# A change to a kernel

A Trainium2 kernel in raw Bass. Each change is traced through the code before it is run; then its result is given, and at the end why.

## The inputs

From the reference program:

~~~python
D_MODEL = 1024
BATCH = 1
SEQ = 512
DEPTH = 1
DEC_BATCH = 8
DEC_SEQ = 1
PAST_LEN = 2048
PAGE_SIZE = 128
HEAD_DIM = 64
N_HEADS = 8
N_KV_HEADS = 2
GROUP = N_HEADS // N_KV_HEADS
ATTN_WIDTH = N_HEADS * HEAD_DIM
KV_WIDTH = N_KV_HEADS * HEAD_DIM
POOL_WIDTH = D_MODEL - ATTN_WIDTH
POOL_WINDOWS = (2, 4, 8, 16)
POOL_GROUP = POOL_WIDTH // len(POOL_WINDOWS)
POOL_BUF = max(POOL_WINDOWS) - 1
IN_WIDTH = ATTN_WIDTH + 2 * KV_WIDTH + POOL_WIDTH
WINDOW = 128
ATTN_BLOCK = 128
N_BUCKETS = 32
MAX_EXACT = 16
REL_MAX_DIST = 128
N_EXPERTS = 32
TOP_K = 4
D_FF = D_MODEL
SWIGLU_LIMIT = 7.0
SWIGLU_ALPHA = 1.702
MOE_BLOCK = 128
EPS = 1e-6
NEG_INF = -1e30
kernel_name = "hybrid_swa_pool_moe_adaln_step"
_drawn_inputs = setup_inputs
def setup_inputs(seed: int = 0) -> dict:
    key = jax.random.key(seed)
    ks = jax.random.split(key, 26)
    def nrm(k, shape, scale):
        return jax.random.normal(k, shape, jnp.float32) * scale
    W_BUF = min(WINDOW, PAST_LEN)
    D = D_MODEL
    return {
        'x_prompt': nrm(ks[0], (BATCH, SEQ, D), 1.0),
        'x_sample': nrm(ks[1], (DEC_BATCH, DEC_SEQ, D), 1.0),
        'cache_k': nrm(ks[2], (DEPTH, DEC_BATCH, W_BUF, N_KV_HEADS, HEAD_DIM), 1.0),
        'cache_v': nrm(ks[3], (DEPTH, DEC_BATCH, W_BUF, N_KV_HEADS, HEAD_DIM), 1.0),
        'state_pool': nrm(ks[4], (DEPTH, DEC_BATCH, POOL_BUF, POOL_WIDTH), 1.0),
        'c_prompt': nrm(ks[5], (BATCH, D), 1.0),
        'c_sample': nrm(ks[6], (DEC_BATCH, D), 1.0),
        'rel_bias': nrm(ks[7], (N_BUCKETS, N_HEADS), 0.5),
        'norm_mix': 1.0 + nrm(ks[8], (DEPTH, D), 0.1),
        'w_ada': nrm(ks[9], (DEPTH, D, 6 * D), D ** -0.5),
        'b_ada': nrm(ks[10], (DEPTH, 6 * D), 0.02),
        'w_in': nrm(ks[11], (DEPTH, D, IN_WIDTH), D ** -0.5),
        'q_norm': 1.0 + nrm(ks[12], (DEPTH, HEAD_DIM), 0.1),
        'k_norm': 1.0 + nrm(ks[13], (DEPTH, HEAD_DIM), 0.1),
        'sinks': nrm(ks[14], (DEPTH, N_HEADS), 1.0),
        'w_pool': nrm(ks[15], (DEPTH, len(POOL_WINDOWS), POOL_GROUP, POOL_GROUP), POOL_GROUP ** -0.5),
        'pool_scale': 0.5 + nrm(ks[16], (DEPTH, POOL_WIDTH), 0.1),
        'w_out': nrm(ks[17], (DEPTH, D, D), D ** -0.5),
        'norm_ffn': 1.0 + nrm(ks[18], (DEPTH, D), 0.1),
        'w_router': nrm(ks[19], (DEPTH, D, N_EXPERTS), D ** -0.5),
        'b_router': nrm(ks[20], (DEPTH, N_EXPERTS), 0.01),
        'w1': nrm(ks[21], (DEPTH, N_EXPERTS, D, 2 * D_FF), D ** -0.5),
        'b1': nrm(ks[22], (DEPTH, N_EXPERTS, 2 * D_FF), 0.01),
        'w2': nrm(ks[23], (DEPTH, N_EXPERTS, D_FF, D), D_FF ** -0.5),
        'b2': nrm(ks[24], (DEPTH, N_EXPERTS, D), 0.01),
    }
def setup_inputs(seed=0):
    import zlib
    import numpy as np
    out = dict(_drawn_inputs(seed))
    spreads = {}
    factors = {'b1': 8.0, 'b2': 8.0}
    for name, (base, spread) in spreads.items():
        noise = np.random.default_rng([zlib.crc32(name.encode()), seed]).standard_normal(out[name].shape)
        drawn = base * np.exp(spread * noise) if base else spread * noise
        out[name] = __import__('jax').numpy.asarray(drawn.astype(out[name].dtype))
    for name, factor in factors.items():
        out[name] = (out[name] * factor).astype(out[name].dtype)
    return out
~~~

## The kernel

This version passes the check below. Parts that the changes do not touch are left out, as marked.

~~~python
from contextlib import ExitStack
import numpy as np
import concourse.bass as bass
from concourse import mybir
from concourse.alu_op_type import AluOpType as ALU
ACT = mybir.ActivationFunctionType
AX_X = mybir.AxisListType.X
F32, F32R, BF16, I32, U32 = (mybir.dt.float32, mybir.dt.float32r, mybir.dt.bfloat16, mybir.dt.int32,
                             mybir.dt.uint32)
P = 128
D = 1024
SEQ, NS = 512, 8
TOK = SEQ + NS
# ... lines 14 to 18 left out
NE, TOPK, DFF = 32, 4, 1024
LIMIT, ALPHA, EPS, NEG = 7.0, 1.702, 1e-6, -1e30
TP = SEQ // P
TT = TP + 1
ROWS = [P] * TP + [NS]
TURN = [0, 1, 2, TP, 3]
KC = D // P
LINE = 3 * P - 1
UNITS, W1_UNITS = 12, 8
BIAS_BUFS = 3
RING = 13
ADA_SLOTS, ADA_MORE = 3, 3
ORDER = "CCBBCBDDADDBBCCDADCBDDADCBCBCBDD"
PINNED = 2
SPLIT = "AB"
CAP = {"A": 256, "B": 128, "C": 64, "D": 32}
ROWS_PER = {"A": 1, "B": 1, "C": 2, "D": 4}
HALVES = {"A": 4, "B": 2, "C": 1, "D": 1}
RANKED = list(range(PINNED)) + sorted(range(PINNED, NE), key=lambda p: "ABCD".index(ORDER[p]))
RANK_CAP = [CAP[ORDER[p]] for p in RANKED]
EXTRAS = 24
FAR = 4096
C_KEY, C_RANK, C_NO, C_SLOT = 0, NE, 2 * NE, 3 * NE
N_ROWS = 3 * NE + 256
# ... lines 43 to 48 left out
HB = counted([HALVES[c] for c in ORDER])
SB = counted([HALVES[c] if c in SPLIT else 0 for c in ORDER])
BB = counted([2 if c == "A" else 1 for c in ORDER])
GATHERED = [16 * sum(2 if c == "A" else 1 for c in ORDER[p % 2:p + 1:2]) for p in range(NE)]
def pe_order():
    units = []
# ... lines 55 to 61 stand in the diff
EARLY = [(1, u) for u in range(1, 5)]
LOADS = [(0, u) for u in range(UNITS)] + [unit for unit in pe_order() if unit[0] and unit not in EARLY]
FREED = [unit for unit in pe_order() if unit not in EARLY]
SLOT = {unit: n for n, unit in enumerate(LOADS[:RING])}
for after, unit in zip(FREED, LOADS[RING:]):
    SLOT[unit] = SLOT[after]
ALL_USED = NE * UNITS
SPLIT_UNITS = [unit for unit in pe_order() if ORDER[unit[0]] in SPLIT]
NTH = {unit: n for n, unit in enumerate(SPLIT_UNITS)}
HI = 4
def unit_dmas(p, u):
    return 2 if u < W1_UNITS and ORDER[p] == "A" else 1
def arrivals():
    total, at = [0] * RING, {}
    for unit in LOADS:
        total[SLOT[unit]] += 16 * unit_dmas(*unit)
# ... lines 78 to 83 stand in the diff
    return o["y_prompt"][0, t * P:(t + 1) * P, :] if t < TP else o["y_sample"].rearrange("b t d -> (b t) d")
class Record:
    pass
def build(nc, i, o):
    m = Record()
    m.i, m.o = i, o
    with ExitStack() as ctx:
        def sem(name):
            return ctx.enter_context(nc.semaphore(name))
        m.sem = sem
        def dram(name, shape, dt):
            return nc.dram_tensor(name, shape, dt).ap()
        base = (nc.sbuf_base + 63) // 64 * 64
        size = {F32: 4, F32R: 4, BF16: 2, I32: 4, U32: 4}
        def at(name, shape, dt, offset):
            return nc.alloc_sbuf_tensor_at(name, shape, dt, offset=offset)
        kept = [base]
        def small(name, shape, dt=F32):
# ... lines 102 to 108 stand in the diff
        m.found = small("found", [P, NE, TT, 5], BF16)
        m.cnt = small("cnt", [P, NE])
# ... lines 111 to 138 left out
        def ot(name, shape, dt=F32):
            t = at(name, shape, dt, over[0])
            over[0] += (int(np.prod(shape[1:])) * size[dt] + 31) // 32 * 32
            assert over[0] <= kept_end
            return t
        raw0 = (kept_end + 63) // 64 * 64
        SLOT_B = 2048 * 4
# ... lines 146 to 155 left out
        m.sp = at("sp", [NS * BUF, PW], F32, s3 + 2048)
# ... lines 157 to 231 left out
        e_at = [raw0 + RING * SLOT_B]
        def et(name, shape, dt=F32):
            t = at(name, shape, dt, e_at[0])
            e_at[0] += (int(np.prod(shape[1:])) * size[dt] + 31) // 32 * 32
            return t
# ... lines 237 to 239 left out
        m.ost = et("ost", [P, D])
        m.bt = et("bt", [12, BIAS_BUFS, 512], F32R)
        e_at[0] = max(e_at[0], H0 + 45696)
        m.sel = et("sel_sb", [12, 9, P], F32R)
        m.sel_row = et("sel_row", [12, 6], F32R)
        m.rows = et("rows_sb", [P, N_ROWS])
        m.offs = et("offs_sb", [P, 3])
        assert e_at[0] <= r0
        x0 = e_at[0]
# ... lines 249 to 252 left out
        aT0 = e_at[0]
        hi0, xTl0, aTl0 = raw0 + RING * SLOT_B, x0 + 3 * KC * P * 4, aT0 + 2 * KC * P * 4
# ... lines 255 to 264 left out
        m.slot_raw = ot("slot_raw", [P, 2])
        m.slot_tok = ot("slot_tok", [P, 6, 2], I32)
        m.slot_gate = ot("slot_gate", [P, 6, 2])
# ... lines 268 to 270 left out
        m.part = ot("part", [P, NE])
# ... lines 272 to 274 left out
        m.zero_e = ot("zero_e", [P, NE])
        m.ex = ot("ex", [P, NE])
        m.base = ot("base", [P, EXTRAS])
        m.eid = ot("eid", [P, NE + EXTRAS + 1], I32)
        m.warm = ot("warm", [P, 1])
# ... lines 280 to 291 stand in the diff
        m.modd = dram("modd", [4, 9, D], F32)
        m.bd = dram("bd", [NE, 12, 512], F32R)
        m.raw_in = [sem(f"raw_in{u}") for u in range(RING)]
        m.early_in = sem("early_in")
        m.x1_out, m.x1_last = sem("x1_out"), sem("x1_last")
# ... lines 297 to 300 left out
def head(nc, m):
    i, o, bank, sem = m.i, m.o, m.bank, m.sem
# ... lines 303 to 449 left out
    def tok(t):
        return slice(t * P, t * P + ROWS[t])
# ... lines 452 to 471 left out
    with nc.Block() as block:
        @block.sync
        def _(sp):
# ... lines 475 to 479 left out
            def load_ada(n):
                c, half = n // 2, n % 2
# ... lines 482 to 559 left out
        def _(gp):
            gp.memset(m.ident[:], 0.0).then_inc(s.pad_ready, 1)
            gp.wait_ge(s.pad_ready, 1)
            gp.affine_select(out=m.ident[:], in_=m.ident[:], compare_op=ALU.not_equal, fill=1.0, base=0,
                             pattern=[[-1, P]], channel_multiplier=1).then_inc(s.ident_ready, 1)
# ... lines 565 to 610 left out
            rows = m.bd.rearrange("e (s l) c -> e s l c", l=2)
# ... lines 612 to 662 left out
            gp.affine_select(out=m.tri[:], in_=m.tri[:], compare_op=ALU.is_ge, fill=0.0, base=0,
                             pattern=[[1, P]], channel_multiplier=-1).then_inc(s.r_init, 1)
            gp.wait_ge(s.r_init, 3)
            gp.iota(m.iota_e[:], pattern=[[1, NE]], base=0, channel_multiplier=0,
                    allow_small_or_imprecise_dtypes=True).then_inc(s.r_init, 1)
            gp.wait_ge(s.r_init, 4)
            gp.iota(m.tok_no[:], pattern=[[0, TT]], base=0, channel_multiplier=1,
                    allow_small_or_imprecise_dtypes=True).then_inc(s.r_init, 1)
# ... lines 671 to 894 left out
        def _(v):
# ... lines 896 to 1113 left out
            def place():
# ... lines 1115 to 1122 left out
            def mixed(t):
# ... lines 1124 to 1132 left out
                for a in range(parts):
                    cs = slice(D // parts * a, D // parts * (a + 1))
                    out = bank[4 + 2 * (t % 2) + a][0:R, :] if t < TP else bank[3][32 * a:32 * a + R, 256:512]
                    done = v.tensor_tensor(m.h2[0:R, n % 2, cs], out, gm[0:R, cs], ALU.mult)
# ... lines 1137 to 1172 left out
        def _(pe):
# ... lines 1174 to 1182 left out
            def ada(n):
                c, half = n // 2, n % 2
# ... lines 1185 to 1296 left out
            def score(t, banks=range(4)):
# ... lines 1298 to 1300 left out
                for j in banks:
# ... lines 1302 to 1310 left out
                    half = slice(64 * odd, 64 * odd + 64)
# ... lines 1312 to 1499 left out
def experts(nc, m):
    bank, i, o = m.bank, m.i, m.o
    sem = m.sem
    unit_used, gu_free = sem("unit_used"), sem("gu_free")
    gmin_ready, silu_ready, act_ready = sem("gmin_ready"), sem("silu_ready"), sem("act_ready")
    ta_tr, a_ev, tx_tr, x_ev = sem("ta_tr"), sem("a_ev"), sem("tx_tr"), sem("x_ev")
    al_done, xl_done, mid_used, hi_done, lo_done = (sem(n) for n in ("al_done", "xl_done", "mid_used", "hi_done",
                                                                     "lo_done"))
    idx_step = sem("idx_step")
    xg_in = [sem("xg_in_even"), sem("xg_in_odd")]
    idx_ready, pc_ready = sem("idx_ready"), sem("pc_ready")
    oh_ready, i_done = sem("oh_ready"), sem("i_done")
    bias_in = [sem(f"b12_in{n}") for n in range(BIAS_BUFS)]
    bias_used, out_ev, scat_done = sem("b12_used"), sem("out_ev"), sem("scat_done")
# ... lines 1514 to 1528 stand in the diff
        extra = eng.value_load(m.eid[0:1, NE + EXTRAS:NE + EXTRAS + 1], min_val=0, max_val=EXTRAS)
        with eng.Fori(0, EXTRAS // 4) as four:
            with eng.If(four * 4 < extra):
                with eng.Fori(0, 4) as q:
                    with eng.If(four * 4 + q < extra):
# ... lines 1534 to 1550 left out
    def out_rows(p, b):
        c = ORDER[p]
        if p == NE - 1:
            return m.gu[:, 1, 0:D // ROWS_PER[c]]
        if b:
            return m.gu[:, 1:3, :].rearrange("p a n -> p (a n)")
        return m.ost[:, 0:D // ROWS_PER[c]]
# ... lines 1558 to 1564 left out
    with nc.Block() as block:
        @block.sync
        def _(sp):
            m.load_unit(sp, 1, *EARLY[1])
            sp.wait_ge(m.x1_last, 2 * 16)
# ... lines 1570 to 1572 left out
            for n in range(UNITS + 1, len(LOADS)):
# ... lines 1574 to 1576 left out
                if p >= PINNED and not u:
                    e[p] = sp.value_load(m.eid[0:1, p:p + 1], min_val=0, max_val=NE - 1)
# ... lines 1579 to 1614 stand in the diff
            def load_bias(e, buf):
                gp.dma_start(m.bt[:, buf, :], m.bd[ds(e), :, :].rearrange("e r c -> (e r) c")).then_inc(bias_in[buf], 16)
# ... lines 1617 to 1633 left out
            def gather(p):
# ... lines 1635 to 1638 left out
                if p >= 2:
                    gp.wait_ge(tx_tr, HB[p - 1])
                for b in range(blocks(ORDER[p])):
                    gp.indirect_dma_start(m.xg[p % 2][:, b, 0:D // n], None, h2d_of[n],
                                          bass.IndirectOffsetOnAxis(ap=m.slot_tok[:, p % 6, b:b + 1], axis=0),
                                          bounds_check=limit[n], oob_is_err=False).then_inc(xg_in[p % 2], 16)
            def scatter(p):
                n = ROWS_PER[ORDER[p]]
                for b in range(blocks(ORDER[p])):
                    k = BB[p] + b
                    gp.wait_ge(out_ev, k + 1)
                    if k:
                        gp.wait_ge(scat_done, 16 * k)
                    gp.indirect_dma_start(yd_of[n],
                                          bass.IndirectOffsetOnAxis(ap=m.slot_tok[:, p % 6, b:b + 1], axis=0),
                                          out_rows(p, b), None, bounds_check=limit[n], oob_is_err=False,
                                          compute_op=ALU.add).then_inc(scat_done, 16)
# ... lines 1656 to 1667 left out
                pick_static(p)
            gp.wait_ge(xg_init, 3)
# ... lines 1670 to 1679 stand in the diff
                gp.sem_inc(gathers, 1)
                load_bias(e, 0)
                gp.wait_ge(i_done, x + (NE + 1))
                gp.tensor_copy(m.bcol[:], m.base[:, ds(x)]).then_inc(pc_ready, 1)
                copy_columns(e, 0)
                gp.wait_ge(idx_ready, x + (NE + 1))
                gp.wait_ge(tx_tr, x * 2 + HB[NE])
                gp.sem_inc(gathers, 1)
# ... lines 1688 to 1705 stand in the diff
                k, n = x_place(c, g)
                to = (m.xTh if split else m.xT)[buf]
                act.wait_ge(tx_tr, before + g + 1)
                nc.scalar.copy(to[:, k:k + n, :].rearrange("p k n -> p (k n)"), bank[6][:, 0:n * P]).then_inc(x_ev, 1)
            def take_act(c, h, before, split):
                k, n = act_place(c, h)
                to = m.aTh if split else m.aT
                act.wait_ge(ta_tr, before + h + 1)
                nc.scalar.activation(to[:, k:k + n, :].rearrange("p k n -> p (k n)"), bank[7][:, 0:n * P],
                                     ACT.Copy, scale=1.0 / ALPHA).then_inc(a_ev, 1)
            def swish(c, h, before):
                gate = gate_up(c, h)[2]
                act.wait_ge(gmin_ready, before + h + 1)
                nc.scalar.activation(gate, gate, ACT.Silu, scale=ALPHA).then_inc(silu_ready, 1)
            def gated(p):
                if p < 0:
                    return
                c = ORDER[p]
                act.wait_ge(unit_used, USED[p, UNITS - 1])
                for b in range(blocks(c)):
                    k = BB[p] + b
                    if k and not b and p < NE - 1:
                        act.wait_ge(scat_done, 16 * k)
                    outs = out_banks(c, b)
                    for n, src in enumerate(outs):
                        w = src.shape[-1]
                        done = nc.scalar.activation(out_rows(p, b)[:, n * w:(n + 1) * w], src, ACT.Copy,
                                                    scale=m.slot_gate[:, p % 6, b:b + 1])
                    done.then_inc(out_ev, 1)
            high_count = [0]
            def high_to(place):
                while high_count[0] < len(SPLIT_UNITS) and USED[SPLIT_UNITS[high_count[0]]] <= place:
                    n = high_count[0]
                    slot = SLOT[SPLIT_UNITS[n]]
                    act.wait_ge(m.raw_in[slot], ARRIVED[SPLIT_UNITS[n]])
                    for h in range(2):
                        if not n + h:
                            act.wait_ge(unit_used, USED[EARLY[-1]])
                        if n >= 2:
                            act.wait_ge(*((unit_used, USED[SPLIT_UNITS[n - 2]]) if h else (mid_used, n - 1)))
# ... lines 1746 to 1751 left out
            def last_act(p, n):
                if p >= 0:
                    c = ORDER[p]
                    h = (2 if c == "A" else 0) + n
                    if h < HALVES[c]:
                        take_act(c, h, HB[p], c in SPLIT)
# ... lines 1758 to 1760 left out
            for p in range(NE):
                c = ORDER[p]
                if c == "A":
# ... lines 1764 to 1775 left out
                    take_act(c, 1, HB[p], True)
                    high_to(USED[p, 6] + 2)
                    static_x(p + 1, 0)
                    high_to(USED[p, 7] + 2)
# ... lines 1780 to 1785 stand in the diff
                last_act(p - 1, 1)
                for g in range(4):
                    high_to(USED[p, 4 + g] + 2)
                    static_x(p + 1, g)
                for h in range(HALVES[c]):
                    swish(c, h, HB[p])
                if p:
                    high_to(USED[p - 1, UNITS - 1] + 2)
                    gated(p - 1)
            last_act(NE - 1, 0)
            last_act(NE - 1, 1)
            gated(NE - 1)
            def one(x):
                for g in range(2):
                    take_x("B", g, 0, x * 2 + HB[NE], False)
                for h in range(2):
                    swish("B", h, x * 2 + HB[NE])
# ... lines 1803 to 1813 stand in the diff
        def _(v):
            steps = [0]
            def step(ins):
                ins.then_inc(rank_step, 1)
# ... lines 1818 to 1821 left out
            def one_hot(p):
# ... lines 1823 to 1831 left out
                if parts == 1:
                    v.tensor_tensor(m.oh[:, :, 0:n], at.unsqueeze(2).to_broadcast([P, TT, n]),
                                    slot.unsqueeze(1).to_broadcast([P, TT, n]), ALU.is_equal).then_inc(oh_ready, 1)
                else:
                    shape = [P, TT, parts, n]
                    v.tensor_tensor(m.oh[:, :, 0:P].rearrange("p t (q n) -> p t q n", q=parts),
                                    at.unsqueeze(2).unsqueeze(3).to_broadcast(shape),
                                    slot.unsqueeze(1).unsqueeze(2).to_broadcast(shape),
                                    ALU.is_equal).then_inc(oh_ready, 1)
            def indices(p):
# ... lines 1842 to 1845 left out
                v.wait_ge(i_done, p + 2 if p else 1)
# ... lines 1847 to 1852 stand in the diff
                if count > 1:
                    v.tensor_reduce(m.slot_gate[:, buf, 0:b], found[:, :, 2:5], AX_X, ALU.add)
# ... lines 1855 to 1860 stand in the diff
                v.tensor_scalar(gate, g, LIMIT, None, ALU.min).then_inc(gmin_ready, 1)
                v.wait_ge(ta_tr, before + first)
                v.tensor_scalar(up, u, LIMIT, -LIMIT, ALU.min, ALU.max).then_inc(gu_free, 1)
            def glu(c, h, before):
                _, _, gate, up = gate_up(c, h)
                v.wait_ge(gu_free, before + h + 1)
                v.wait_ge(silu_ready, before + h + 1)
                v.scalar_tensor_tensor(up, up, 1.0, gate, ALU.add, ALU.mult).then_inc(act_ready, 1)
            def swiglu(p, first, place):
                c = ORDER[p]
                v.wait_ge(unit_used, place)
                if p >= 2 and ORDER[p - 2] == "A" and c in "AB":
                    v.wait_ge(scat_done, 16 * BB[p - 1])
                if c in SPLIT:
                    limit(c, first, HB[p], first)
                    low_to(place + 2)
                    limit(c, first + 1, HB[p], first)
                    glu(c, first, HB[p])
                    glu(c, first + 1, HB[p])
                else:
                    limit(c, 0, HB[p], 0)
                    low_to(place + 2)
                    glu(c, 0, HB[p])
            low_count = [0]
            def low_to(place):
                while low_count[0] < len(SPLIT_UNITS) and USED[SPLIT_UNITS[low_count[0]]] <= place:
                    n = low_count[0]
                    slot = SLOT[SPLIT_UNITS[n]]
                    for h in range(2):
                        half = slice(h * D, (h + 1) * D)
                        v.wait_ge(hi_done, 2 * n + h + 1)
                        v.tensor_tensor(m.rawr[slot][:, half], m.raw[:, slot, half],
                                        m.hi[:, (2 * n + h) % HI, :].bitcast(F32), ALU.subtract).then_inc(lo_done, 1)
                    low_count[0] += 1
# ... lines 1895 to 1908 left out
            def last_act(p, n):
                low_act(p, (2 if ORDER[p] == "A" else 0) + n)
# ... lines 1911 to 1963 left out
            v.tensor_reduce(m.slot_gate[:, 0, 0:1], bank[6][:, 8:11].unsqueeze(1), AX_X, ALU.add).then_inc(gates_ready, 1)
# ... lines 1965 to 1971 left out
            for p in range(NE):
                c = ORDER[p]
                if c == "A":
# ... lines 1975 to 1984 left out
                    low_to(USED[p, 4] + 2)
                    low_act(p, 0)
                    low_to(USED[p, 5] + 2)
                    low_act(p, 1)
# ... lines 1989 to 1994 stand in the diff
                indices(p + 2)
                low_to(USED[p, 3] + 1)
                last_act(p - 1, 1)
                low_to(USED[p, 4] + 1)
                for g in range(4):
                    low_to(USED[p, 4 + g] + 1)
                    low_x(p + 1, g)
                    if not g:
                        one_hot(p + 3)
# ... lines 2004 to 2035 stand in the diff
            def mm(out, lhsT, rhs, start=False, stop=False):
                return nc.tensor.matmul(out, lhsT, rhs, start=start, stop=stop, skip_group_check=True)
# ... lines 2038 to 2043 left out
            def find_slots(p):
                if p < NE:
                    pe.wait_ge(oh_ready, p + 1)
                    if p > 1:
                        pe.wait_ge(x_ev, HB[p - 1])
                        pe.wait_ge(xl_done, SB[p - 1])
                    find(ORDER[p], m.pb[:, p % 4] if p else m.found[:, 0], 5 if p else 2)
            def turn_x(c, g, xg):
# ... lines 2052 to 2055 left out
                last.then_inc(tx_tr, 1)
            def turn_rows(p, g):
                if p < NE and g < HALVES[ORDER[p]]:
# ... lines 2059 to 2061 left out
                    else:
                        pe.wait_ge(x_ev, HB[p] + g)
# ... lines 2064 to 2167 left out
            def up_static(p, u):
                if ORDER[p] in SPLIT:
                    split_unit(p, u)
                elif (p, u) in EARLY:
                    pe.wait_ge(m.early_in, len(EARLY) * 16)
                    up_unit(ORDER[p], u, m.early[p, u][:], m.xT[p % 2])
                else:
                    slot = SLOT[p, u]
                    pe.wait_ge(m.raw_in[slot], ARRIVED[p, u])
                    up_unit(ORDER[p], u, m.raw[:, slot, :], m.xT[p % 2])
            def down(p):
                c = ORDER[p]
                pe.wait_ge(a_ev, HB[p + 1])
                pe.wait_ge(al_done, SB[p + 1])
                if p:
                    pe.wait_ge(out_ev, BB[p])
                down_bias(c, m.bt[:, p % BIAS_BUFS, :])
                for u in range(W1_UNITS, UNITS):
                    if c in SPLIT:
                        split_unit(p, u)
                    else:
                        slot = SLOT[p, u]
                        pe.wait_ge(m.raw_in[slot], ARRIVED[p, u])
                        down_unit(c, u, slot)
            def turn_last_act(p, n):
                if p >= 0:
                    c = ORDER[p]
                    h = (2 if c == "A" else 0) + n
                    if h < HALVES[c]:
                        turn_act(c, h, HB[p], SB[p] + (h if c in SPLIT else 0))
# ... lines 2198 to 2210 left out
            for p in range(NE):
                c = ORDER[p]
                pe.wait_ge(bias_in[p % BIAS_BUFS], 16 * (p // BIAS_BUFS + 1))
                if p:
                    pe.wait_ge(gu_free, HB[p])
                if p >= 2 and ORDER[p - 2] == "A" and c in "AB":
                    pe.wait_ge(out_ev, BB[p - 1])
                bias = m.bt[:, p % BIAS_BUFS, :]
                up_bias(c, 0, bias)
                pe.wait_ge(x_ev, HB[p + 1])
                pe.wait_ge(xl_done, SB[p + 1])
                if c == "A":
# ... lines 2223 to 2230 left out
                    pe.wait_ge(gu_free, HB[p] + 2)
                    up_bias(c, 1, bias)
                    up_static(p, 4)
                    turn_act(c, 0, HB[p], SB[p])
                    up_static(p, 5)
                    turn_act(c, 1, HB[p], SB[p] + 1)
                    up_static(p, 6)
# ... lines 2238 to 2243 stand in the diff
                        turn_last_act(p - 1, 0)
                    if u == 3:
                        turn_last_act(p - 1, 1)
                    if u == 2:
                        find_slots(p + 2)
                    if u >= 4:
                        turn_rows(p + 1, u - 4)
# ... lines 2251 to 2259 stand in the diff
                pe.wait_ge(idx_ready, x + (NE + 1))
                pe.wait_ge(xg_in[0], x * 16 + (GATHERED[NE - 2] + 16))
                turn_x("B", 0, m.xg[0])
                pe.wait_ge(x_ev, x * 2 + (HB[NE] + 1))
                turn_x("B", 1, m.xg[0])
                pe.wait_ge(x_ev, x * 2 + (HB[NE] + 2))
                pe.wait_ge(bias_in[0], x * 16 + 16 * (-(-NE // BIAS_BUFS) + 1))
                pe.wait_ge(gu_free, x * 2 + HB[NE])
                pe.wait_ge(out_ev, x + BB[NE])
# ... lines 2269 to 2272 left out
                for h in range(2):
                    turn_act("B", h, x * 2 + HB[NE], SB[NE])
                pe.wait_ge(a_ev, x * 2 + (HB[NE] + 2))
                down_bias("B", m.bt[:, 0, :])
# ... lines 2277 to 2282 stand in the diff
        ("new_v_prompt", (1, 1, P, NKV, HD)), ("new_pool_prompt", (1, 1, BUF, PW)),
        ("new_k_sample", (1, NS, P, NKV, HD)), ("new_v_sample", (1, NS, P, NKV, HD)),
# ... lines 2285 to 2289 left out
def constants():
# ... lines 2291 to 2301 left out
    rows = np.zeros((1, N_ROWS), np.float32)
# ... lines 2303 to 2315 left out
        for half in range(2):
# ... lines 2317 to 2324 left out
def kernel(**inputs):
# ... lines 2326 to 2328 left out
    arrays, ins, outs = {}, {}, {}
    for name, a in {**inputs, **constants()}.items():
        a = np.ascontiguousarray(a)
        arrays[f"in_{name}"] = a
        ins[name] = nc.dram_tensor(f"in_{name}", a.shape, mybir.dt.from_np(a.dtype), kind="ExternalInput").ap()
    for name, shape in OUTS:
        outs[name] = nc.dram_tensor(f"out_{name}", shape, F32, kind="ExternalOutput").ap()
# ... lines 2336 to 2338 left out
~~~

## The check

Each version is built for the chip and then run in the instruction-level simulator with its race detector on. The run must end, and the outputs must be finite and agree with the reference within bounds. A version can fail by a data race, a semaphore race, a deadlock, NaN or inf, wrong values, a read of memory that it has not written, or a refusal by the build. The simulator fills memory that was never written with NaN and refuses most reads of bytes that still belong to an earlier tile.

## Change 1, to the kernel above

~~~diff
--- before.py
+++ after.py
@@ -55,7 +55,7 @@
     for p in range(NE + 1):
         up = [(p, u) for u in range(W1_UNITS)] if p < NE else []
         down = [(p - 1, u) for u in range(W1_UNITS, UNITS)] if p else []
-        cut = 4 if p < NE and ORDER[p] == "A" else W1_UNITS
+        cut = 0 if p == NE - 1 else 4 if p < NE and ORDER[p] == "A" else W1_UNITS
         units += up[:cut] + down + up[cut:]
     return units
 USED = {unit: n + 1 for n, unit in enumerate(pe_order())}
@@ -78,6 +78,10 @@
         at[unit] = total[SLOT[unit]]
     return at, total
 ARRIVED, SLOT_TOTAL = arrivals()
+LAST_A = max(p for p in range(NE) if ORDER[p] == "A")
+LAST_SPLIT = max(p for p in range(NE) if ORDER[p] in SPLIT)
+assert all(ORDER[p] in "CD" for p in range(LAST_A + 2, NE, 2)) and ORDER[-2:] == "DD" and LAST_SPLIT < NE - 2
+X_PASS = 27
 def ds(i, n=1):
     return bass.ds(i, n)
 def y_rows(o, t):
@@ -102,7 +106,8 @@
             t = at(name, shape, dt, kept[0])
             kept[0] += (int(np.prod(shape[1:])) * size[dt] + 31) // 32 * 32
             return t
-        m.bank = [ctx.enter_context(nc.psum_tensor(f"bank{b}", [P, 512], F32)) for b in range(8)]
+        m.psum = ctx.enter_context(nc.psum_tensor("banks", [P, 8, 512], F32))
+        m.bank = [m.psum[:, b, :] for b in range(8)]
         m.ident = small("ident", [P, P])
         m.eps = small("eps", [P, 1])
         m.posm = small("posm", [P, NE, TT])
@@ -280,12 +285,20 @@
         m.cmp = at("cmp", [P, NE, NE], F32, aT0)
         m.behind = at("behind", [P, EXTRAS, NE], F32, x0 + KC * P * 4)
         m.begun = at("begun", [P, EXTRAS, NE], F32, aT0 + 4096)
-        m.yf = at("yf", [P, TP, D], F32, raw0)
-        m.yfs = at("yfs", [D // NS // 2, P], F32, raw0 + TP * 4096)
-        m.xf = at("xf", [P, TP, D], F32, raw0 + RING * SLOT_B)
-        m.gf = at("gf", [P, D], F32, x0 + 3 * KC * P * 4)
-        m.xfs = at("xfs", [D // NS // 2, P], F32, x0 + 5 * KC * P * 4)
-        m.gfs = at("gfs", [D // NS // 2, P], F32, x0 + 5 * KC * P * 4 + P * 4)
+        ROW_B = D * 4
+        xg0 = hi0 + HI * ROW_B
+        m.yf = at("yf", [P, TP, D], F32, hi0)
+        m.xf = [at(f"xf{n}", [P, D], F32, place)
+                for n, place in enumerate((xg0 + ROW_B, x0 + ROW_B, xTl0, xTl0 + ROW_B))]
+        m.gf = at("gf", [P, D], F32, aT0 + ROW_B)
+        m.xfs = at("xfs", [P, 256], F32, aTl0 + ROW_B)
+        m.gfs = at("gfs", [P, 256], F32, aTl0 + ROW_B + 1024)
+        m.yfs = at("yfs", [P, 256], F32, aTl0 + ROW_B + 2048)
+        m.ostg = at("ostg", [P, D], F32, xTl0 + 2 * ROW_B)
+        m.g_d = at("g_d", [P, 256], F32, aTl0 + ROW_B + 3072)
+        m.of_tok = ot("of_tok", [P, TOK])
+        m.tokens = et("tokens", [P, TOK])
+        assert e_at[0] <= nc.sbuf_usable_end
         m.h2d = dram("h2d", [TOK, D], F32)
         m.yd = dram("yd", [TOK, D], F32)
         m.skew = dram("skew", [NH, P * LINE], F32)
@@ -1514,15 +1527,20 @@
     xg_init, warmed = sem("xg_init"), sem("warmed")
     eid_ready, extra_ready, rank_step, gates_ready = (sem(n) for n in ("eid_ready", "extra_ready", "rank_step",
                                                                        "gates_ready"))
-    summed, gathers, stores = sem("summed"), sem("gathers"), sem("stores")
-    gf_in, f_scaled, f_added, f_ready, f_out = (sem(n) for n in ("gf_in", "f_scaled", "f_added", "f_ready", "f_out"))
+    gathers = sem("gathers")
+    gf_in, f_step, g_step, f_added, f_ready, f_out = (sem(n) for n in ("gf_in", "f_step", "g_step", "f_added", "f_ready",
+                                                                       "f_out"))
     y_in = [sem(f"y_in{t}") for t in range(TT)]
+    tokens_ready, tok_ready, scaled, combined = (sem(n) for n in ("tokens_ready", "tok_ready", "scaled", "combined"))
     yd_of = {n: m.yd.rearrange("t (h c) -> (t h) c", h=n) if n > 1 else m.yd for n in (1, 2, 4)}
     h2d_of = {n: m.h2d.rearrange("t (h c) -> (t h) c", h=n) if n > 1 else m.h2d for n in (1, 2, 4)}
+    GF_ALL = (TP + 1 + 8) * 16
     def tok(t):
         return slice(t * P, t * P + ROWS[t])
-    def by_64(rows):
-        return rows.rearrange("t (a c) -> (t a) c", c=P)
+    def quarter(rows, q):
+        return rows[:, 256 * q:256 * q + 256]
+    def in_quarter(tile, q):
+        return tile[32 * q:32 * q + NS, :]
     def blocks(c):
         return 2 if c == "A" else 1
     def extras(eng, body):
@@ -1579,36 +1597,31 @@
                 if n >= RING:
                     sp.wait_ge(unit_used, USED[FREED[n - RING]])
                 m.load_unit(sp, e[p], p, u)
+                if (p, u) == (X_PASS, 0):
+                    sp.wait_ge(unit_used, USED[LAST_A, UNITS - 1])
+                    sp.wait_ge(m.x1_out, 3 * 16)
+                    sp.wait_ge(m.x1_last, 2 * 16)
+                    for t in range(TP):
+                        sp.dma_start(m.xf[t][:], y_rows(o, t)).then_inc(gf_in, 16)
+                    sp.dma_start(m.gf[:], m.modd[3, NS:NS + 1, :].to_broadcast([P, D])).then_inc(gf_in, 16)
+                    for q in range(4):
+                        sp.dma_start(in_quarter(m.xfs, q), quarter(y_rows(o, TP), q)).then_inc(gf_in, 16)
+                        sp.dma_start(in_quarter(m.gfs, q), quarter(m.modd[3, 0:NS, :], q)).then_inc(gf_in, 16)
             def load_extra(x):
                 ex = sp.value_load(m.eid[0:1, ds(x + NE)], min_val=0, max_val=NE - 1)
                 for u in range(UNITS):
                     sp.wait_ge(unit_used, x * UNITS + (ALL_USED + u + 1 - UNITS))
                     m.load_unit(sp, ex, 0, u)
-            sp.wait_ge(unit_used, USED[SPLIT_UNITS[-1]])
-            sp.dma_start(m.gf[:], m.modd[3, NS:NS + 1, :].to_broadcast([P, D])).then_inc(gf_in, 16)
-            sp.dma_start(m.gfs[:], by_64(m.modd[3, 0:NS, :])).then_inc(gf_in, 16)
-            sp.wait_ge(m.x1_out, 3 * 16)
-            sp.wait_ge(m.x1_last, 2 * 16)
-            for t in range(TP):
-                sp.dma_start(m.xf[:, t, :], y_rows(o, t)).then_inc(gf_in, 16)
-            sp.dma_start(m.xfs[:], by_64(y_rows(o, TP))).then_inc(gf_in, 16)
             sp.wait_ge(extra_ready, 1)
             sp.wait_ge(unit_used, ALL_USED)
             extra = extras(sp, load_extra)
-            sp.wait_ge(unit_used, extra * UNITS + ALL_USED)
-            sp.wait_ge(summed, 1)
             for t in range(TP):
-                sp.dma_start(m.yf[:, t, :], m.yd[tok(t), :]).then_inc(y_in[t], 16)
-            sp.dma_start(m.yfs[:], by_64(m.yd[tok(TP), :])).then_inc(y_in[TP], 16)
-            for t in range(TP):
-                if t == 1:
-                    sp.wait_ge(f_added, 1)
-                else:
-                    sp.wait_ge(f_ready, max(t, 1))
-                sp.dma_start(y_rows(o, t), m.yf[:, t, :]).then_inc(f_out, 16)
-            sp.wait_ge(f_ready, TP)
-            sp.dma_start(by_64(y_rows(o, TP)), m.yfs[:]).then_inc(f_out, 16)
-            sp.wait_ge(f_out, TT * 16)
+                sp.wait_ge(f_ready, extra * TT + (t + 1))
+                sp.dma_start(y_rows(o, t), m.xf[t][:]).then_inc(f_out, 16)
+            sp.wait_ge(f_ready, extra * TT + TT)
+            for q in range(4):
+                sp.dma_start(quarter(y_rows(o, TP), q), in_quarter(m.xfs, q)).then_inc(f_out, 16)
+            sp.wait_ge(f_out, (TP + 4) * 16)
         @block.gpsimd
         def _(gp):
             limit = {n: gp.to_reg(TOK * n - 1) for n in (1, 2, 4)}
@@ -1670,10 +1683,23 @@
             for p in range(NE + 2):
                 if p:
                     bias(p + 1)
-                if p >= 2:
+                if p >= 2 and p - 2 < NE - 1:
                     scatter(p - 2)
                 pick_static(p + 4)
                 gather(p + 2)
+                if p == 3:
+                    gp.iota(m.tokens[:], pattern=[[1, TOK]], base=-FAR, channel_multiplier=0,
+                            allow_small_or_imprecise_dtypes=True).then_inc(tokens_ready, 1)
+            gp.wait_ge(scat_done, 16 * BB[NE - 1])
+            for t in (TP - 1, *range(TP - 1)):
+                gp.dma_start(m.yf[:, t, :], m.yd[tok(t), :]).then_inc(y_in[t], 16)
+            for q in range(4):
+                gp.dma_start(in_quarter(m.yfs, q), quarter(m.yd[tok(TP), :], q)).then_inc(y_in[TP], 16)
+            gp.wait_ge(gf_in, GF_ALL)
+            gp.wait_ge(y_in[TP - 1], 16)
+            gp.tensor_tensor(m.yf[:, TP - 1, :], m.yf[:, TP - 1, :], m.gf[:], ALU.mult).then_inc(g_step, 1)
+            gp.wait_ge(g_step, 1)
+            gp.tensor_tensor(m.xf[TP - 1][:], m.xf[TP - 1][:], m.yf[:, TP - 1, :], ALU.add).then_inc(g_step, 1)
             def one(x):
                 e = gp.value_load(m.eid[0:1, ds(x + NE)], min_val=0, max_val=NE - 1)
                 gp.wait_ge(bias_used, x + NE)
@@ -1688,18 +1714,8 @@
                 gp.indirect_dma_start(m.xg[0][:, 0, :], None, m.h2d,
                                       bass.IndirectOffsetOnAxis(ap=m.slot_tok[:, 0, 0:1], axis=0),
                                       bounds_check=limit[1], oob_is_err=False).then_inc(xg_in[0], 16)
-                gp.wait_ge(out_ev, x + (BB[NE] + 1))
-                gp.sem_inc(stores, 1)
-                gp.indirect_dma_start(m.yd, bass.IndirectOffsetOnAxis(ap=m.slot_tok[:, 0, 0:1], axis=0),
-                                      m.ost[:], None, bounds_check=limit[1], oob_is_err=False,
-                                      compute_op=ALU.add).then_inc(scat_done, 16)
-                gp.wait_ge(scat_done, x * 16 + 16 * (BB[NE] + 1))
-            gp.wait_ge(scat_done, 16 * BB[NE])
             gp.wait_ge(extra_ready, 1)
             extras(gp, one)
-            gp.sem_inc(summed, 1)
-            gp.wait_ge(f_scaled, 2)
-            gp.tensor_tensor(m.yf[:, 1, :], m.yf[:, 1, :], m.xf[:, 1, :], ALU.add).then_inc(f_added, 1)
         @block.scalar
         def _(act):
             def take_x(c, g, buf, before, split):
@@ -1780,6 +1796,11 @@
                     for h in range(2, 4):
                         swish(c, h, HB[p])
                     continue
+                if p == NE - 1:
+                    last_act(p - 1, 0)
+                    gated(p - 1)
+                    swish(c, 0, HB[p])
+                    continue
                 high_to(USED[p, 1] + 2)
                 last_act(p - 1, 0)
                 high_to(USED[p, 3] + 2)
@@ -1803,11 +1824,12 @@
                 for h in range(2):
                     take_act("B", h, x * 2 + HB[NE], False)
                 act.wait_ge(unit_used, x * UNITS + (ALL_USED + UNITS))
-                act.wait_ge(scat_done, x * 16 + 16 * BB[NE])
+                act.wait_ge(combined, x * TT + TT)
                 for n, src in enumerate(out_banks("B", 0)):
                     done = nc.scalar.activation(m.ost[:, n * 512:(n + 1) * 512], src, ACT.Copy,
                                                 scale=m.slot_gate[:, 0, 0:1])
                 done.then_inc(out_ev, 1)
+            act.wait_ge(scat_done, 16 * BB[NE - 1])
             act.wait_ge(extra_ready, 1)
             extras(act, one)
         @block.vector
@@ -1847,6 +1869,9 @@
                 if p >= 6:
                     v.wait_ge(scat_done, 16 * BB[p - 5])
                 slots(n, b, p % 6, p + 1)
+                if p == NE - 1:
+                    v.wait_ge(tokens_ready, 1)
+                    rows_of_tokens()
             def slots(n, b, buf, count):
                 found = bank[6][:, 0:5 * b].rearrange("p (b w) -> p b w", w=5)
                 v.tensor_reduce(m.slot_raw[:, 0:b], found[:, :, 0:2], AX_X, ALU.add).then_inc(idx_step, 1)
@@ -1855,6 +1880,24 @@
                 v.wait_ge(idx_step, count)
                 v.tensor_scalar(m.slot_tok[:, buf, 0:b], m.slot_raw[:, 0:b], float(n),
                                 m.offs[:, n // 2:n // 2 + 1], ALU.mult, ALU.add).then_inc(idx_ready, 1)
+            f_count = [0]
+            def f_next(ins):
+                ins.then_inc(f_step, 1)
+                f_count[0] += 1
+                v.wait_ge(f_step, f_count[0])
+            def rows_of_tokens():
+                v.tensor_scalar(m.of_tok[:], m.tokens[:], m.slot_raw[:, 0:1], None, ALU.is_equal).then_inc(tok_ready, 1)
+            def final_rows(n, t):
+                v.wait_ge(combined, n + 1)
+                if t == TP:
+                    v.tensor_tensor(m.yfs[0:96 + NS, :], m.bank[4 * (n % 2)][0:96 + NS, 0:256], m.gfs[0:96 + NS, :],
+                                    ALU.mult).then_inc(f_step, 1)
+                    v.wait_ge(f_step, f_count[0] + 1)
+                    v.tensor_tensor(m.xfs[0:96 + NS, :], m.xfs[0:96 + NS, :], m.yfs[0:96 + NS, :],
+                                    ALU.add).then_inc(f_ready, 1)
+                    return
+                rows = m.xf[t][:].rearrange("p (q c) -> p q c", c=256)
+                v.tensor_tensor(rows, rows, m.psum[:, 4 * (n % 2):4 * (n % 2) + 4, 0:256], ALU.add).then_inc(f_ready, 1)
             def limit(c, h, before, first):
                 g, u, gate, up = gate_up(c, h)
                 v.wait_ge(act_ready, before + first)
@@ -1989,6 +2032,15 @@
                     low_to(USED[p, 7] + 1)
                     swiglu(p, 2, USED[p, 7])
                     continue
+                if p == NE - 1:
+                    low_to(ALL_USED)
+                    v.wait_ge(gf_in, GF_ALL)
+                    for q in range(4):
+                        part = slice(32 * q, 32 * q + 32)
+                        copied = v.tensor_copy(m.g_d[part, :], m.gf[part, 256 * q:256 * q + 256])
+                    f_next(copied)
+                    swiglu(p, 0, USED[p, 7])
+                    continue
                 low_to(USED[p, 1] + 2)
                 last_act(p - 1, 0)
                 low_to(USED[p, 2] + 1)
@@ -2004,32 +2056,55 @@
                 swiglu(p, 0, USED[p, 7])
                 if p == ORDER.index("A") - 2:
                     extra_passes()
-            low_to(ALL_USED)
-            last_act(NE - 1, 0)
-            last_act(NE - 1, 1)
+            for t in range(TP - 1):
+                v.wait_ge(y_in[t], 16)
+                f_next(v.tensor_tensor(m.yf[:, t, :], m.yf[:, t, :], m.gf[:], ALU.mult))
+                f_next(v.tensor_tensor(m.xf[t][:], m.xf[t][:], m.yf[:, t, :], ALU.add))
+            v.wait_ge(y_in[TP], 4 * 16)
+            whole = slice(0, 96 + NS)
+            f_next(v.tensor_tensor(m.yfs[whole, :], m.yfs[whole, :], m.gfs[whole, :], ALU.mult))
+            f_next(v.tensor_tensor(m.xfs[whole, :], m.xfs[whole, :], m.yfs[whole, :], ALU.add))
+            v.wait_ge(unit_used, ALL_USED)
+            v.scalar_tensor_tensor(m.ostg[:, 0:256], bank[4][:, 0:256], m.slot_gate[:, (NE - 1) % 6, 0:1], m.g_d[:],
+                                   ALU.mult, ALU.mult).then_inc(scaled, 1)
+            v.wait_ge(g_step, 2)
+            for n, t in enumerate(range(TT)):
+                final_rows(n, t)
             def one(x):
                 v.wait_ge(pc_ready, x * 3 + (2 * NE + 1))
                 v.scalar_tensor_tensor(m.oh[:, :, 0:P], m.pcol[:, 0, :].unsqueeze(2).to_broadcast([P, TT, P]), m.bcol[:, 0:1],
                                        row(C_SLOT, P).unsqueeze(1).to_broadcast([P, TT, P]), ALU.subtract,
                                        ALU.is_equal).then_inc(oh_ready, 1)
                 v.wait_ge(i_done, x + (NE + 2))
-                v.wait_ge(scat_done, x * 16 + 16 * BB[NE])
+                v.wait_ge(tx_tr, x * 2 + HB[NE])
                 slots(1, 1, 0, x + (NE + 1))
+                v.wait_ge(combined, x * TT + TT)
+                rows_of_tokens()
                 v.wait_ge(unit_used, x * UNITS + (ALL_USED + W1_UNITS))
                 for h in range(2):
                     limit("B", h, x * 2 + HB[NE], 0)
                 for h in range(2):
                     glu("B", h, x * 2 + HB[NE])
+                v.wait_ge(unit_used, x * UNITS + (ALL_USED + UNITS))
+                for n in range(2):
+                    half = slice(512 * n, 512 * n + 512)
+                    done = v.scalar_tensor_tensor(m.ostg[:, half], bank[4 + n][:], m.slot_gate[:, 0, 0:1], m.gf[:, half],
+                                                  ALU.mult, ALU.mult)
+                done.then_inc(scaled, 1)
+                v.wait_ge(f_ready, x * TT + TT)
+                for n, t in enumerate(range(TT)):
+                    v.wait_ge(combined, x * TT + (TT + n + 1))
+                    if t == TP:
+                        v.tensor_tensor(m.yfs[whole, :], bank[4 * (n % 2)][whole, 0:256], m.gfs[whole, :],
+                                        ALU.mult).then_inc(f_step, 1)
+                        v.wait_ge(f_step, x + (f_count[0] + 2))
+                        v.tensor_tensor(m.xfs[whole, :], m.xfs[whole, :], m.yfs[whole, :], ALU.add).then_inc(f_ready, 1)
+                        continue
+                    rows = m.xf[t][:].rearrange("p (h c) -> p h c", c=512)
+                    v.tensor_tensor(rows, rows, m.psum[:, 4 * (n % 2):4 * (n % 2) + 2, :], ALU.add).then_inc(f_ready, 1)
+            v.wait_ge(scat_done, 16 * BB[NE - 1])
             v.wait_ge(extra_ready, 1)
             extras(v, one)
-            v.wait_ge(gf_in, 16 * (2 + TT))
-            for t in range(TT):
-                y, x, g = (m.yf[:, t, :], m.xf[:, t, :], m.gf[:]) if t < TP else (m.yfs[:], m.xfs[:], m.gfs[:])
-                v.wait_ge(y_in[t], 16)
-                v.tensor_tensor(y, y, g, ALU.mult).then_inc(f_scaled, 1)
-                if t != 1:
-                    v.wait_ge(f_scaled, t + 1)
-                    v.tensor_tensor(y, y, x, ALU.add).then_inc(f_ready, 1)
         @block.tensor
         def _(pe):
             tr = nc.tensor.transpose
@@ -2238,6 +2313,12 @@
                     turn_rows(p + 1, 0)
                     up_static(p, 7)
                     continue
+                if p == NE - 1:
+                    turn_last_act(p - 1, 0)
+                    down(p - 1)
+                    for u in range(W1_UNITS):
+                        up_static(p, u)
+                    continue
                 for u in range(W1_UNITS):
                     up_static(p, u)
                     if u == 1:
@@ -2251,9 +2332,33 @@
                 if p:
                     down(p - 1)
             turn_last_act(NE - 1, 0)
-            turn_last_act(NE - 1, 1)
             down(NE - 1)
+            def combine(before, quarters):
+                for n, t in enumerate(range(TT)):
+                    b = 4 * (n % 2)
+                    if n >= 2:
+                        pe.wait_ge(f_ready, before + (n - 1))
+                    for q in range(4):
+                        part, cols = (slice(32 * q, 32 * q + 32), slice(0, 256)) if quarters else (
+                            slice(0, P), slice(256 * q, 256 * q + 256))
+                        to = m.of_tok[part, tok(t)]
+                        if t == TP:
+                            rows = out_rows(NE - 1, 0) if quarters else m.ost[:]
+                            last = mm(bank[b][32 * q:32 * q + NS, 0:256], to, rows[part, cols], start=True, stop=True)
+                        elif quarters:
+                            last = mm(bank[b + q][:, 0:256], to, m.ostg[part, cols], start=True, stop=True)
+                        elif q < 2:
+                            last = mm(bank[b + q][:], to, m.ostg[:, 512 * q:512 * q + 512], start=True, stop=True)
+                    last.then_inc(combined, 1)
+            pe.wait_ge(tok_ready, 1)
+            pe.wait_ge(gu_free, HB[NE])
+            pe.wait_ge(x_ev, HB[NE])
+            pe.wait_ge(a_ev, HB[NE])
+            pe.wait_ge(scaled, 1)
+            pe.wait_ge(out_ev, BB[NE])
+            combine(0, True)
             def one(x):
+                pe.wait_ge(f_ready, x * TT + TT)
                 pe.wait_ge(oh_ready, x + (NE + 1))
                 pe.wait_ge(x_ev, x * 2 + HB[NE])
                 find("B", m.pb[:, 0])
@@ -2277,6 +2382,10 @@
                 for u in range(W1_UNITS, UNITS):
                     pe.wait_ge(m.raw_in[u], x * 16 + (SLOT_TOTAL[u] + 16))
                     down_unit("B", u, u)
+                pe.wait_ge(tok_ready, x + 2)
+                pe.wait_ge(scaled, x + 2)
+                pe.wait_ge(out_ev, x + (BB[NE] + 1))
+                combine(x * TT + TT, False)
             pe.wait_ge(extra_ready, 1)
             extras(pe, one)
 OUTS = [("y_prompt", (1, SEQ, D)), ("y_sample", (NS, 1, D)), ("new_k_prompt", (1, 1, P, NKV, HD)),
~~~

### Trace

1. The hunks in order.
 - `pe_order`: `cut = 0` for pass 31.
 - New constants `LAST_A`, `LAST_SPLIT`, `X_PASS` and an assert.
 - PSUM becomes one tensor of 8 banks with views.
 - Final tiles move to `hi0`, `xg0`, `x0`, `xTl0`, `aT0`, `aTl0`; `ostg`, `g_d`, `of_tok`, `tokens` are new.
 - Semaphores `f_step`, `g_step`, `tokens_ready`, `tok_ready`, `scaled`, `combined` are added; `summed`, `stores` and `f_scaled` go.
 - SP loads x and gate at (27,0) and stores on `f_ready`.
 - Pool drops the last and extra scatters, loads `yf`/`yfs` and finishes tile 3.
 - ACT, DVE and PE get a short pass 31. PE adds rows through `combine`; extras do the same.

2. Constants. ORDER has A at 8, 16, 22; B at 25, 27, 29; D at 30, 31. So `LAST_A` = 22 and `LAST_SPLIT` = 29 < 30. Passes 24, 26, 28, 30 are C, C, C, D. The assert holds.

3. Unit order. At p = 31, `pe_order` gives down(30), then up(31); down(31) follows at p = 32. PE runs `turn_last_act(30, 0)`, `down(p - 1)`, eight `up_static`, then `down(NE - 1)`. `USED`, `SLOT` and `ARRIVED` come from the same list, so they agree.

4. Could pass 31 deadlock? PE needs `x_ev` HB[32], produced by ACT during pass 30 via `static_x(p + 1, g)`. `down(30)` needs `a_ev` HB[31]; ACT's first action at 31 is `last_act(p - 1, 0)`. `gated(30)` waits for unit (30,11) and the scatters through 29; `gated(29)` ran in ACT pass 30 and Pool scatters 29 at p = 31. DVE's swiglu for 31 needs HB[31] of `ta_tr`, given by PE's `turn_last_act(30, 0)`. `down(31)` waits `out_ev` BB[31], which `gated(30)` gives. No cycle.

5. SP at (27,0). It waits for `USED[22, 11]`, already reached by then. `gf_in` gets 4 + 1 + 8 = 13 DMAs, 208, and `GF_ALL` = (4+1+8)*16 = 208. Destinations: `xg0 + ROW_B` is the second block of `xg[0]`, `x0 + ROW_B` the second half of the even xT, and `xTl0`, `xTl0 + ROW_B` the even low buffer. The exact allocations are left out, but the offsets (3*4096 for xTl0, 2*4096 for aTl0) fit two blocks even, one odd. From pass 8 on, only A uses second blocks and only split even passes use the low buffer; after 22 there are none. `gf` and the four 1024-byte tiles fill the second blocks of aT and aTl: A only again.

6. `yf` at `hi0` occupies 4*4096 bytes, all four `hi` slots. Pool loads it after `scat_done` reaches 16*BB[31]. That covers scatter 30, hence `out_ev` of 30 and PE's use of the last split unit in 29. ACT writes and DVE reads of `hi` come before. The same wait orders yd reads behind every accumulating scatter.

7. `ostg` at `xTl0 + 8192` is the odd low buffer, last used in pass 29. DVE writes it after `ALL_USED`. Closed by that wait.

8. Are the indices right? `slot_tok` is raw*n + offset, and the iota begins at -FAR, so a raw value of token-4096 matches column token; an empty slot has raw 0, outside -4096..-3577. The constants behind `offs` are left out, yet `FAR` and bounds checking agree with this. `slot_raw` for 31 is written last, `idx_step` has been waited for in `slots`, and `tokens_ready` comes from Pool at p = 3.

9. Pass 31 layout is four groups of 32 partitions. `g_d[32q+r, c]` = gf[256q+c]. `ostg` = bank 4 * gate[31%6=1] * `g_d`. The matmul with K = 32 for q yields columns 256q in bank b+q at 0:256, and `final_rows` views xf as (q c) with c = 256. Values match. Sample rows use the ungated-by-gf `out_rows`, then multiply by `gfs`. Also correct.

10. Banks at first combine: 0-3 need `gu_free` HB[32]; 4 needs `scaled` and `out_ev`; 5 needs `out_ev`; 6 needs `x_ev` and index reads, the latter before `tok_ready` on DVE; 7 needs `a_ev`. n = 2, 3, 4 wait `f_ready` 1, 2, 3, releasing n-2. For n = 4, the matmuls write partitions 32q..32q+7 of bank 0, and DVE reads 0:104; n = 2 wrote all 128 partitions at those columns, so the bytes are written. The four row tiles write four different quadrants; the Trainium skill's PSUM page measures the fault within one bank × quadrant.

11. Partitions 8..31 of each group in `xfs`, `gfs`, `yfs` are read by `m.yfs[whole, :]` without a DMA under those names. Is that NaN? The bytes lie in aTl's second block, filled across partitions by low activations of the A passes, so they are finite; lane results in those partitions are never stored, since `in_quarter` takes only 8 rows. Ownership by overlapping fixed-address names is not shown to be refused; the kernel itself uses address aliases such as `rawr` on `raw`. A residual risk.

12. Another concern: after `ALL_USED`, ACT's `gated(31)` and DVE's `scaled` instruction both read bank 4, unordered. The Trainium skill's PSUM page says that even two reads of one bank × quadrant collide on silicon. In a simulated race check two reads conflict over no bytes; whether bank conflicts of reads are flagged is not shown. The extras repeat this on banks 4 and 5. This is the second residual risk.

13. Counters. DVE calls f_next 1 + 6 + 2 = 9 times; tile 4 then waits 10. Extra x waits x+11, as each adds one. `f_ready` rises 5 per combine; waits x*5+5 and x*5+n-1+5 match. `tok_ready` x+2, `scaled` x+2 and `combined` x*5+6.. match. `f_out` is 8 DMAs, 128. Tile 3 comes from Pool and DVE waits `g_step` 2 before adding.

14. Extras reuse: slot_tok buffer 0 was last read by scatter 30, covered by DVE's wait before `extras`; later trips use `tx_tr`. `ost` and `ostg` rewrites wait `combined`. `slot_gate` rewriting follows `i_done`, and PE gets there only after the previous `f_ready`. PE touches bank 6 after all five reads.

15. Space: `of_tok` and `tokens` add 2080 bytes each; totals cannot be formed from the printed lines. Pointer scalar, fp32 matmul and Pool operands in SBUF are legal.

16. No certain fault appears. The riskiest access is the joint reading of bank 4, ordered against writers by `pe.wait_ge(scaled, 1)` and `pe.wait_ge(out_ev, BB[NE])`; next are the spare lanes of `gfs`. The forecast is a pass.

Verdict before the run: it passes the check (chance of passing: 71 in 100).

### Result

The version read memory that it had not written, or went out of bounds.

~~~text
RuntimeError: Attempt to read data for sbuf tensor yfs_223 (id: 180) accessed memory that's potentially conflicting with
  - aTl_191 (line 103, 
~~~

## Trying a fix

Step 11 found it: `yfs_223` (id 180) is read over 104 partitions though its DMAs own 32; the others still belong to `aTl_191`, line 103, where the message is cut. `xfs` and `gfs` share it. Reading only loaded quarters needs no memset or new ordering.

~~~diff
--- before.py
+++ after.py
@@ -1888,12 +1888,14 @@
             def rows_of_tokens():
                 v.tensor_scalar(m.of_tok[:], m.tokens[:], m.slot_raw[:, 0:1], None, ALU.is_equal).then_inc(tok_ready, 1)
+            def by_quarter(to, a, b, op):
+                for q in range(4):
+                    done = v.tensor_tensor(in_quarter(to, q), in_quarter(a, q), in_quarter(b, q), op)
+                return done
             def final_rows(n, t):
                 v.wait_ge(combined, n + 1)
                 if t == TP:
-                    v.tensor_tensor(m.yfs[0:96 + NS, :], m.bank[4 * (n % 2)][0:96 + NS, 0:256], m.gfs[0:96 + NS, :],
-                                    ALU.mult).then_inc(f_step, 1)
+                    by_quarter(m.yfs, m.bank[4 * (n % 2)][:, 0:256], m.gfs, ALU.mult).then_inc(f_step, 1)
                     v.wait_ge(f_step, f_count[0] + 1)
-                    v.tensor_tensor(m.xfs[0:96 + NS, :], m.xfs[0:96 + NS, :], m.yfs[0:96 + NS, :],
-                                    ALU.add).then_inc(f_ready, 1)
+                    by_quarter(m.xfs, m.xfs, m.yfs, ALU.add).then_inc(f_ready, 1)
                     return
                 rows = m.xf[t][:].rearrange("p (q c) -> p q c", c=256)
@@ -2062,7 +2064,6 @@
                 f_next(v.tensor_tensor(m.xf[t][:], m.xf[t][:], m.yf[:, t, :], ALU.add))
             v.wait_ge(y_in[TP], 4 * 16)
-            whole = slice(0, 96 + NS)
-            f_next(v.tensor_tensor(m.yfs[whole, :], m.yfs[whole, :], m.gfs[whole, :], ALU.mult))
-            f_next(v.tensor_tensor(m.xfs[whole, :], m.xfs[whole, :], m.yfs[whole, :], ALU.add))
+            f_next(by_quarter(m.yfs, m.yfs, m.gfs, ALU.mult))
+            f_next(by_quarter(m.xfs, m.xfs, m.yfs, ALU.add))
             v.wait_ge(unit_used, ALL_USED)
             v.scalar_tensor_tensor(m.ostg[:, 0:256], bank[4][:, 0:256], m.slot_gate[:, (NE - 1) % 6, 0:1], m.g_d[:],
@@ -2096,8 +2097,7 @@
                     v.wait_ge(combined, x * TT + (TT + n + 1))
                     if t == TP:
-                        v.tensor_tensor(m.yfs[whole, :], bank[4 * (n % 2)][whole, 0:256], m.gfs[whole, :],
-                                        ALU.mult).then_inc(f_step, 1)
+                        by_quarter(m.yfs, bank[4 * (n % 2)][:, 0:256], m.gfs, ALU.mult).then_inc(f_step, 1)
                         v.wait_ge(f_step, x + (f_count[0] + 2))
-                        v.tensor_tensor(m.xfs[whole, :], m.xfs[whole, :], m.yfs[whole, :], ALU.add).then_inc(f_ready, 1)
+                        by_quarter(m.xfs, m.xfs, m.yfs, ALU.add).then_inc(f_ready, 1)
                         continue
                     rows = m.xf[t][:].rearrange("p (h c) -> p h c", c=512)
~~~

Every read of `xfs`, `gfs` and `yfs` now covers only the eight rows per group that DMAs or earlier operations wrote. Only the fourth operation of each set increments, as with `g_d`, so `f_step` and `f_ready` keep their counts. The combine and the extra passes had not been reached by this point of the vector stream, so a fault there, such as the joint reads of bank 4, may still appear. A pass is the likelier outcome. Chance of passing: 77 in 100.

The patched version failed with a data race.

~~~text
PsumBankConflict: PSUM bank conflict (core 0): DVE READ(banks) and the earlier Activation READ(banks) both use PSUM bank 4, partitions 0-31, and nothing orders them: the earlier instruction is Activation instruction #652 and engine DVE is only synchronized with Activation instructions through #651. Two engines may not access one 2048-byte PSUM bank within the same 32-partition quadrant at the same time, reads included and whether or not their bytes overlap (here partitions 0-127 on Activation and 0-127 on DVE): the bank is one single-ported RAM per partition and the hardware does not arbitrate. On trn2 the NEFF runs to completion and NRT reports TRAINIUM_NC_ERROR_TYPE_PSUM_COLLISION (NRT_EXEC_COMPLETED_WITH_ERR, code 1004), a colliding read can return corrupted data and a colliding Activation or DVE write is mostly dropped; measured for every pairing of a PE write, an Activation read or write and a DVE read or write in one block, clean across quadrants and across banks. Order the two with a semaphore wait, or put them on different banks. (neuron-cc's scheduler fences such pairs, in a
~~~

### A second try, on top of the first

The partial reads are gone; step 12's second risk, hidden behind them, now shows. In pass 31 ACT's `gated(NE - 1)` copies bank 4 to the row tile, likely instruction #652. The added `scaled` operation on DVE reads bank 4 into `m.ostg`. Both wait only for `unit_used` at `ALL_USED`, so DVE knows ACT through #651 and both reads share the bank's quadrants. PE waits for both, which orders neither against the other. The message is cut after the neuron-cc remark. The extra passes repeat the pair on bank 4 and, likely, 5. DVE has to wait for the `out_ev` that ends ACT's read: `BB[NE]`, then `x + (BB[NE] + 1)`. ACT needs nothing from `scaled` before those increments, so this direction closes no cycle.

~~~diff
--- before.py
+++ after.py
@@ -2067,4 +2067,5 @@
             f_next(by_quarter(m.xfs, m.xfs, m.yfs, ALU.add))
             v.wait_ge(unit_used, ALL_USED)
+            v.wait_ge(out_ev, BB[NE])
             v.scalar_tensor_tensor(m.ostg[:, 0:256], bank[4][:, 0:256], m.slot_gate[:, (NE - 1) % 6, 0:1], m.g_d[:],
                                    ALU.mult, ALU.mult).then_inc(scaled, 1)
@@ -2088,4 +2089,5 @@
                     glu("B", h, x * 2 + HB[NE])
                 v.wait_ge(unit_used, x * UNITS + (ALL_USED + UNITS))
+                v.wait_ge(out_ev, x + (BB[NE] + 1))
                 for n in range(2):
                     half = slice(512 * n, 512 * n + 512)
~~~

ACT's reads of banks 4 and 5 now end before DVE's begin, in pass 31 and in each extra pass. The next `out_ev` increment waits for `combined`, which PE gives after `scaled`, so it is ordered after DVE's wait and is no semaphore race. No count changes. What stays untried is the combine itself, its row tiles and the bookkeeping of the extra passes, whose numbers agree when recounted. A pass is likely. Chance of passing: 77 in 100.

The patched version passed the check.

The patched version passed (it was not run on a chip). The reads by quarter cure the first fault. The `out_ev` waits cure the second and give up only the overlap of ACT's and DVE's reads. `out_banks`, which gives the banks that ACT reads, is among the lines left out; the message names bank 4 alone, so bank 5 in the extra passes is inferred. No run shows that an extra pass executed, so its hunks are unproven. "ACT needs nothing from `scaled`" holds for pass 31; in an extra pass ACT waits for `combined`, which follows the `scaled` of the pass before, so no cycle closes there either. The "partial reads" that the second try calls gone are the reads of lanes not written; the reads by quarter are themselves partial.

## Why change 1 failed

The first rule is the check's own: most reads of bytes that still belong to an earlier tile are refused, DVE's here among them. Before the change `yfs` had `D // NS // 2` = 64 partitions, and one DMA through `by_64` filled all that DVE read. On a chip (not run) this read harms nothing: the Trainium skill's VectorE page makes each partition an independent lane, and only the eight rows per group are stored.

The second rule is that of step 12's PSUM page, and the check enforces it for reads too: two engines that read one bank and quadrant need an order between them. Before the change the printed lines had ACT alone evacuate the down result.

The trace in hindsight. Step 11 reached the exact place and left it as a residual risk, and step 16 then said that no certain fault appears, which is false. Step 11 answered "Is that NaN?" with finite leftovers, then wrote that ownership of overlapping addresses "is not shown to be refused". The check states that the simulator "refuses most reads of bytes that still belong to an earlier tile", so finite contents could not close it. Its spare lanes "of each group" are only in the first three groups, since `whole` stops after partition 103. The `rawr` on `raw` comparison proves nothing about unwritten lanes.

Step 12 named the second fault correctly, then doubted that the check flags reads; the run shows that it does. The waits that step 16 quotes, `pe.wait_ge(scaled, 1)` and `pe.wait_ge(out_ev, BB[NE])`, do order the reads against later writers, as it says, but give no order between the two readers. On a chip (not run) the pair is a hazard if the reads overlap.

To carry over. When a tile laid over an older tile's bytes is written only in part, compare the bytes written under its name with the full slice that each engine reads, even where the spare lanes are never stored. When a second engine starts to read a PSUM bank in a 32-partition quadrant that another engine also reads, look for an order between the two readers, not only between each reader and the writer.
